# A change to a kernel

A Trainium2 kernel in raw Bass for eight cores. Each change is traced through the code before it is run; then its result is given, and at the end why.

## The inputs

From the reference program:

~~~python
D_MODEL = 1024
BATCH = 1
SEQ = 1024
DEPTH = 1
DEC_BATCH = 1
DEC_SEQ = 64
PAST_LEN = 1024
CHUNK = 64
HEAD_DIM = 64
N_HEADS = (D_MODEL // 2) // HEAD_DIM
ATT_DIM = N_HEADS * HEAD_DIM
CONV_DIM = D_MODEL // 2
CONV_W = 3
MIX_DIM = ATT_DIM + CONV_DIM
IN_DIM = 4 * ATT_DIM + N_HEADS + 4 * CONV_DIM
SPLIT_POINTS = (ATT_DIM, 2 * ATT_DIM, 3 * ATT_DIM, 4 * ATT_DIM, 4 * ATT_DIM + N_HEADS,
                4 * ATT_DIM + N_HEADS + CONV_DIM, 4 * ATT_DIM + N_HEADS + 2 * CONV_DIM,
                4 * ATT_DIM + N_HEADS + 3 * CONV_DIM)
Q_BLOCK = 128
ATTN_SCALE = HEAD_DIM ** -0.5
EPS = 1e-6
NEG = -1e30
kernel_name = "fox_shortconv_parallel_hybrid_step"
_drawn_inputs = setup_inputs
def setup_inputs(seed: int = 0) -> dict:
    key = jax.random.key(seed)
    ks = jax.random.split(key, 16)
    f32 = jnp.float32
    x_prompt = jax.random.normal(ks[0], (BATCH, SEQ, D_MODEL), f32)
    x_sample = jax.random.normal(ks[1], (DEC_BATCH, DEC_SEQ, D_MODEL), f32)
    cache_k = jax.random.normal(ks[2], (DEPTH, DEC_BATCH, PAST_LEN, N_HEADS, HEAD_DIM), f32)
    cache_v = jax.random.normal(ks[3], (DEPTH, DEC_BATCH, PAST_LEN, N_HEADS, HEAD_DIM), f32)
    cache_logf = jax.nn.log_sigmoid(3.0 + jax.random.normal(ks[4], (DEPTH, DEC_BATCH, PAST_LEN, N_HEADS), f32))
    state_conv = 0.5 * jax.random.normal(ks[5], (DEPTH, DEC_BATCH, CONV_W - 1, CONV_DIM), f32)
    norm_g = 1.0 + 0.01 * jax.random.normal(ks[6], (DEPTH, D_MODEL), f32)
    w_in = jax.random.normal(ks[7], (DEPTH, D_MODEL, IN_DIM), f32) * D_MODEL ** -0.5
    b_f = jax.random.uniform(ks[8], (DEPTH, N_HEADS), f32, minval=1.0, maxval=6.0)
    q_norm_g = 1.0 + 0.01 * jax.random.normal(ks[9], (DEPTH, HEAD_DIM), f32)
    k_norm_g = 1.0 + 0.01 * jax.random.normal(ks[10], (DEPTH, HEAD_DIM), f32)
    conv_w = jax.random.normal(ks[11], (DEPTH, CONV_W, CONV_DIM), f32) * CONV_W ** -0.5
    att_out_g = 1.0 + 0.01 * jax.random.normal(ks[12], (DEPTH, ATT_DIM), f32)
    conv_out_g = 1.0 + 0.01 * jax.random.normal(ks[13], (DEPTH, CONV_DIM), f32)
    w_out = jax.random.normal(ks[14], (DEPTH, MIX_DIM, D_MODEL), f32) * (0.5 * MIX_DIM ** -0.5)
    return {"x_prompt": x_prompt, "x_sample": x_sample, "cache_k": cache_k, "cache_v": cache_v,
            "cache_logf": cache_logf, "state_conv": state_conv, "norm_g": norm_g, "w_in": w_in,
            "b_f": b_f, "q_norm_g": q_norm_g, "k_norm_g": k_norm_g, "conv_w": conv_w,
            "att_out_g": att_out_g, "conv_out_g": conv_out_g, "w_out": w_out}
def setup_inputs(seed=0):
    import zlib
    import numpy as np
    out = dict(_drawn_inputs(seed))
    spreads = {}
    factors = {'cache_logf': 27.115,
     'state_conv': 9.285,
     'norm_g': 3.817,
     'q_norm_g': 8.0,
     'k_norm_g': 5.107,
     'att_out_g': 64.0,
     'conv_out_g': 64.0}
    for name, (base, spread) in spreads.items():
        noise = np.random.default_rng([zlib.crc32(name.encode()), seed]).standard_normal(out[name].shape)
        drawn = base * np.exp(spread * noise) if base else spread * noise
        out[name] = __import__('jax').numpy.asarray(drawn.astype(out[name].dtype))
    for name, factor in factors.items():
        out[name] = (out[name] * factor).astype(out[name].dtype)
    return out
~~~

## The kernel

This version passes the check below. Parts that the changes do not touch are left out, as marked.

~~~python
from contextlib import ExitStack
import concourse.bass as bass
from concourse import mybir
ALU = mybir.AluOpType
ACT = mybir.ActivationFunctionType
AX = mybir.AxisListType.X
F32 = mybir.dt.float32
F32R = mybir.dt.float32r
BF16 = mybir.dt.bfloat16
NCORES = 8
P = 128
DM = 1024
KD = DM // P
NH = 8
HD = 64
AD = NH * HD
CD = 512
CJ = CD // P
SEQ = 1024
NS = 64
QS = 10
PAST = 1024
PB = SEQ // P
OWN = PB - 1
NT = PB
NEW = PB
NB = 2 * PB + 1
EPS = 1e-6
HALO = 2
YC = P + QS
# ... lines 31 to 33 left out
KVF = 2 * AD + NH
CHUNKS = [(0, 320), (320, 640), (640, KVF)]
# ... lines 36 to 41 left out
NOUT = DM // P
OUT_ITEMS = [("z", 0), ("z", 1), ("z", 2), ("z", 3), ("a", 0), ("a", 1), ("a", 2), ("a", 3)]
SMALL = {}
for _name, _n in (("gx", KD), ("gq", 1), ("gk", 1), ("gk_row", HD), ("ga_g", CJ), ("gc_g", CJ), ("tap", CJ * 3), ("past", CJ * 2),
                  ("b_bc", NH), ("vis", NB), ("bias", NB)):
    SMALL[_name] = (sum(n for _, n in SMALL.values()), _n)
NSMALL = sum(n for _, n in SMALL.values())
TILES = list(range(PB))
# ... lines 50 to 61 stand in the diff
    with ctx:
        LIMIT = 229368
        def region(first, end=LIMIT):
            spot = [first]
            def put(name, shape, dt):
                size = 2 if dt == BF16 else 4
                for n in shape[1:]:
                    size *= n
                t = nc.alloc_sbuf_tensor_at(name, shape, dt, offset=spot[0])
                spot[0] += (size + 31) // 32 * 32
                assert spot[0] <= end, (name, spot[0], end)
                return t
            return put, spot
        put, spot = region(16512)
        squares_f = put("squares_f", [P, 2 * P], F32)
        ident, upto_f = squares_f[:, 0:P], squares_f[:, P:2 * P]
# ... lines 78 to 86 left out
        gx, gq, gk, gk_row, ga_g, gc_g, tap, past, b_bc, vis, bias = (small_f[:, c0:c0 + n] for c0, n in SMALL.values())
# ... lines 88 to 107 left out
        rden = put("rden", [P, NH + 1], F32)
        ho = put("ho", [P, KD, OC], F32)
        r_own = put("r_own", [P, OC], F32)
        own_at = spot[0]
        scratch = put("scratch", [P, KD * OC], F32)
        own_sq = scratch[:, :].rearrange("p (k n) -> p k n", k=KD)
        q_f = scratch[:, 0:CJ * YC].rearrange("p (j n) -> p j n", j=CJ)
        q_sq = scratch[:, CJ * YC:2 * CJ * YC].rearrange("p (j n) -> p j n", j=CJ)
        gates, _ = region(own_at, spot[0])
        gc = gates("gc", [P, CJ, YC], F32)
        ga = gates("ga", [P, CJ, YC], F32)
        z_at = spot[0]
        z = put("z", [P, CJ, YC], F32)
        masks_f = region(z_at, spot[0])[0]("masks_f", [P, MASKS], F32)
        z_inv = put("z_inv", [P, YC], F32)
        conv_at = spot[0]
        z_sq = put("z_sq", [P, CJ, YC], F32)
        conv, _ = region(conv_at, spot[0])
# ... lines 126 to 128 left out
        a_sq = region(conv_at, spot[0])[0]("a_sq", [P, CJ, YC], F32)
# ... lines 130 to 134 left out
        v_at = spot[0]
        v_sb = put("v_sb", [P, NT, AD], F32)
        k_fresh = region(v_at + K_NEW_IN * AD * 4, v_at + PB * AD * 4)[0]("k_fresh", [NS, AD], F32)
        keys_at = spot[0]
        k_sq = put("k_sq", [P, AD], F32)
        kn = put("kn", [P, 2, AD], F32)
        keys_end = spot[0]
# ... lines 142 to 148 stand in the diff
        put, spot = region(first)
        x_at = first + 2 * KD * KVF * 4
        w_hi = put("w_hi", [P, KD, KVF], F32R)
# ... lines 152 to 158 stand in the diff
        sel = put("sel", [P, NH, P], F32R)
        neg_ct = put("neg_ct", [P, NB * P], F32R)
        sums_at = spot[0]
        total = put("total", [P, NB, NH], F32)
        before = put("before", [P, NB, NH], F32)
# ... lines 164 to 166 left out
        sums_end = spot[0]
        pt_s = put("pt_s", [P, PB + 1, P], F32)
        prob = put("prob", [P, 2, SEQ], F32)
        pt = put("pt", [P, 2, PB, 2, P], F32)
        assert spot[0] <= x_at + KD * 2 * P * 4
# ... lines 172 to 176 left out
        assert spot[0] <= x_at + KD * 2 * P * 4
        put, spot = region(x_at + KD * 2 * P * 4)
        ckt = put("ckt", [P, CJ, PAST], F32)
        y_out = put("y_out", [P, NOUT, YC], F32)
        put, _ = region(sums_at, sums_end)
        y_sum = put("y_sum", [P, 3, YC], F32)
        ps = ctx.enter_context(nc.psum_tensor("ps", [P, 8, 512], F32))
        sem = lambda name: ctx.enter_context(nc.semaphore(name))
        consts_loaded = sem("consts_loaded")
        small_loaded = sem("small_loaded")
        x_first_loaded = [sem("x_first_loaded_0"), sem("x_first_loaded_1")]
# ... lines 188 to 194 stand in the diff
        cache_lf_loaded = sem("cache_lf_loaded")
        residual_loaded = sem("residual_loaded")
        k_stored = sem("k_stored")
        v_stored = sem("v_stored")
        lf_stored = sem("lf_stored")
# ... lines 200 to 214 left out
        w_low_made = sem("w_low_made")
# ... lines 216 to 231 left out
        own_normed = sem("own_normed")
# ... lines 233 to 244 left out
        z_normed = sem("z_normed")
        gates_made = sem("gates_made")
        z_gated = sem("z_gated")
# ... lines 248 to 259 left out
        den_inverted = sem("den_inverted")
        p_turned = sem("p_turned")
        p_taken_dve = sem("p_taken_dve")
        p_taken_act = sem("p_taken_act")
# ... lines 264 to 269 left out
        weighed = sem("weighed")
        att_put = sem("att_put")
# ... lines 272 to 290 left out
        def slot(b):
            return (b + RAW) % SLOTS
        def block(b):
            i = slot(b)
            return w_raw[:, i, 0:KD * P] if i < RAW else ring[:, i - RAW, :]
        def out_block(branch, n):
            return NOWN + OUT_ITEMS.index((branch, n // 2))
        def block_ready(b):
            return block_loaded[slot(b)], 16 * ((b + RAW) // SLOTS + (slot(b) >= RAW))
        def block_used(b):
            if b < NOWN:
                return block_made, b + 1
            branch, m = OUT_ITEMS[b - NOWN]
            return (out_z_made if branch == "z" else out_a_made), 2 * m + 2
        def own_cols(kind):
# ... lines 306 to 312 stand in the diff
        def x_raw(p):
            return (xr1 if p == 1 else xr0)[:, :].rearrange("p (k n) -> p k n", n=P)
        C_GROUPS = [(0, 4, True), (4, 8, True), (8, 12, False), (12, 16, True), (16, 17, False)]
        S_BANK = 5
        def c_taken(g):
# ... lines 318 to 320 left out
        def c_turned_at(g):
            s0, s1, _ = C_GROUPS[g]
# ... lines 323 to 326 left out
        def _(sp):
# ... lines 328 to 330 left out
                    sp.wait_ge(x_low_made, p if p > 2 else 1)
                sp.dma_start(x_raw(p), x_tiles[t]).then_inc(x_loaded[p % 2], 16)
            def load_x_part(p, k0, k1, loaded):
                sp.dma_start(x_raw(p)[:, k0:k1, :], x_tiles[TILES[p]][:, k0:k1, :]).then_inc(loaded, 16)
            def load_xt(p):
# ... lines 336 to 353 stand in the diff
                sp.dma_start(block(b), w_blocks[b]).then_inc(block_loaded[i], 16)
            sp.dma_start(small_f[:, :], small).then_inc(small_loaded, 16)
            load_w(0)
            load_x_part(0, 0, XK, x_first_loaded[0])
            load_x_part(1, 0, XK, x_first_loaded[1])
            load_w(1)
            load_x_part(0, XK, KD, x_loaded[0])
# ... lines 361 to 382 stand in the diff
                load_x(p + 1)
                load_block(3 * p)
                load_xt(p + 1)
                load_block(3 * p + 1)
# ... lines 387 to 391 left out
            for b in range(3 * LAST - 1, NOWN):
                load_block(b)
# ... lines 394 to 399 left out
            for b in range(NOWN, NOWN + 2):
                load_block(b)
            sp.wait_ge(chunk_made, 3 * NT)
            sp.dma_start(cv[:, :, :], cached_v).then_inc(cache_v_loaded, 16)
            load_block(NOWN + 2)
# ... lines 405 to 408 left out
            load_block(NOWN + 3)
# ... lines 410 to 415 left out
            for b in range(NOWN + 4, NOWN + NOUT):
                load_block(b)
            for j in range(0, NOUT, 2):
                sp.wait_ge(y_made, min(j + 2, NOUT - 1))
                if j + 2 == NOUT:
# ... lines 421 to 426 left out
            sp.wait_ge(y_stored, 16 * NOUT // 2)
        @program.scalar
        def _(act):
            def x_high(p):
                act.wait_ge(x_loaded[p % 2], 16 * (p // 2 + 1))
                if p >= 2:
                    act.wait_ge(chunk_made, 3 * (p - 1))
                k0 = XK if p < 2 else 0
                act.copy(x_view(p)[:, k0:KD, 0, :], x_raw(p)[:, k0:KD, :]).then_inc(x_high_made, 1)
            def x_first(p):
# ... lines 437 to 444 stand in the diff
                act.wait_ge(xt_loaded, 16 * (p + 1))
                act.activation(xt[:, :], xt[:, :], ACT.Square, accum_out=x_ss[:, t:t + 1]).then_inc(x_squared, 1)
                act.wait_ge(x_squared, p + 1)
                act.activation(x_rms[:, t:t + 1], x_ss[:, t:t + 1], ACT.Sqrt, scale=1.0 / DM, bias=eps_c[:, :]).then_inc(x_rooted, 1)
            def chunk_ready(p, c):
                act.wait_ge(chunk_made, chunks_made(p, c))
            def chunk_view(p, c):
                c0, c1 = CHUNKS[c]
                return ps[:, chunk_bank(p, c), 0:c1 - c0]
# ... lines 454 to 458 left out
            def square_b(p):
# ... lines 460 to 466 left out
                act.activation(v_sb[:, t, 0:V_B], bank[:, K_B:K_B + V_B], ACT.Copy, scale=x_inv[:, t:t + 1])
            def k_root(p):
# ... lines 469 to 471 left out
                act.activation(k_rms[:, t, :], k_ss[:, t, :], ACT.Sqrt, scale=1.0 / HD, bias=k_eps[:, t:t + 1]).then_inc(k_rooted, 1)
            def take_vf(p):
# ... lines 474 to 477 left out
                act.activation(v_sb[:, t, V_B:AD], bank[:, 0:V_C], ACT.Copy, scale=x_inv[:, t:t + 1])
                act.activation(fx[:, t, :], bank[:, V_C:V_C + NH], ACT.Copy, scale=x_inv[:, t:t + 1]).then_inc(vf_taken, 1)
            def kt_high(p):
# ... lines 481 to 483 left out
                if p == 0:
                    act.activation(kt_new[:, :, :], bank[:, :, 0:NS], ACT.Copy, scale=gk[:, :])
                for odd, (r, _) in enumerate(HALVES):
                    ins = act.copy(kt[r, odd:NH:2, t * P:(t + 1) * P], bank[r])
                ins.then_inc(kt_high_made, 1)
# ... lines 489 to 491 left out
            w_high(0, 0, W_FIRST)
            x_first(0)
            w_high(0, W_FIRST, KVF)
            x_first(1)
            w_high(1)
            x_high(0)
# ... lines 498 to 518 stand in the diff
            take_vf(1)
            tok(2)
            for p in range(2, LAST):
                if p > 2:
                    x_high(p + 1)
                square_a(p)
                if p == 4:
                    act.wait_ge(q_summed, 2)
                    for n in range(2):
                        act.activation(q_sq[:, 2 * n:2 * n + 2, :], ps[:, 6 + n, 0:2 * YC].rearrange("p (j n) -> p j n", n=YC), ACT.Sqrt,
                                       scale=1.0 / HD, bias=eps_c[:, :]).then_inc(q_rooted, 1)
# ... lines 530 to 538 left out
                tok(p + 1)
# ... lines 540 to 543 left out
                if p == 5:
                    act.wait_ge(q_scaled, 1)
                    for odd, (r, other) in enumerate(HALVES):
                        for to in (r, other):
                            ins = act.copy(qp_hi[to, odd:NH:2, :], q_f[r, :, 0:P])
                    ins.then_inc(q_high_made, 1)
# ... lines 550 to 560 left out
            act.activation(z_inv[:, :], ps[:, 7, 0:YC], ACT.Sqrt, scale=1.0 / CD, bias=eps_c[:, :]).then_inc(z_rooted, 1)
# ... lines 562 to 565 left out
            def take_c(g):
                s0, s1, _ = C_GROUPS[g]
# ... lines 568 to 581 left out
            def p_second(i):
                act.wait_ge(p_turned, 2 * i + 4)
                if i >= 4:
                    act.wait_ge(weighed, i // 2 - 1)
                act.copy(pt[:, i // 2 % 2, CJ:PB, i % 2, :], ps[:, 6, :].rearrange("p (b n) -> p b n", n=P)).then_inc(p_taken_act, 1)
            def att_high(j):
                act.wait_ge(att_put, j + 1)
# ... lines 589 to 592 left out
            act.activation(ga[:, :, :], ga[:, :, :], ACT.Silu).then_inc(gates_made, 1)
            act.activation(gc[:, :, :], gc[:, :, :], ACT.Silu).then_inc(gates_made, 1)
# ... lines 595 to 598 left out
            act.copy(pt_s[0:NS, NEW, :], ps[0:NS, 6, 0:P]).then_inc(p_taken_act, 1)
            soft(1)
            p_second(0)
            for i in range(2, NH):
                soft(i)
                if i == 2:
                    act.wait_ge(sample_weighed, 1)
                    act.wait_ge(sample_den_made, 1)
                    act.activation(o_s[:, :], ps[:, 2, 0:P], ACT.Copy, scale=rden[:, NH:NH + 1]).then_inc(o_taken, 1)
# ... lines 608 to 617 left out
            act.activation(a_inv[:, :], ps[:, 6, 0:YC], ACT.Sqrt, scale=1.0 / AD, bias=eps_c[:, :]).then_inc(a_rooted, 1)
        @program.gpsimd
        def _(pool):
# ... lines 621 to 626 left out
            pool.memset(head_ones[0:HD, 0:HD], 1.0).then_inc(pads_made, 1)
            pool.memset(head_ones[HD:P, HD:P], 1.0).then_inc(pads_made, 1)
            pool.wait_ge(pads_made, 7)
            pool.wait_ge(own_squared, 1)
            for n, half in enumerate((CJ, 2, 1)):
# ... lines 632 to 644 left out
            for n in range(NOUT - 1):
# ... lines 646 to 649 left out
        def _(dve):
            done = [0]
            def link(ins):
                done[0] += 1
                ins.then_inc(dve_chain, 1)
                dve.wait_ge(dve_chain, done[0])
            def x_low(p):
                dve.wait_ge(x_high_made, p + 1)
                v = x_view(p)
                ks = slice(XK if p < 2 else 0, KD)
                dve.tensor_tensor(v[:, ks, 1, :], x_raw(p)[:, ks, :], v[:, ks, 0, :].bitcast(F32), ALU.subtract).then_inc(x_low_made, 1)
            def x_first(p):
                dve.wait_ge(x_first_high, p + 1)
                v = x_view(p)
                dve.tensor_tensor(v[:, 0:XK, 1, :], x_raw(p)[:, 0:XK, :], v[:, 0:XK, 0, :].bitcast(F32), ALU.subtract).then_inc(x_first_low, 1)
# ... lines 665 to 671 stand in the diff
                dve.wait_ge(x_rooted, p + 1)
                dve.tensor_scalar(k_eps[:, t:t + 1], x_ss[:, t:t + 1], EPS / DM, EPS * EPS, ALU.mult, ALU.add)
                dve.reciprocal(x_inv[:, t:t + 1], x_rms[:, t:t + 1]).then_inc(x_inverted, 1)
            def k_sum(p):
                t = TILES[p]
                dve.wait_ge(k_squared, p + 1)
                dve.tensor_reduce(k_ss[:, t, :], k_sq[:, :].rearrange("p (h d) -> p h d", h=NH), AX, ALU.add).then_inc(k_summed, 1)
            def k_norm(p):
                t = TILES[p]
                heads = lambda a: a.rearrange("p (h d) -> p h d", d=HD)
# ... lines 682 to 685 left out
                na = K_A // HD
                for c, (h0, h1) in enumerate(((0, na), (na, NH))):
                    src = ps[:, chunk_bank(p, c), 0:(h1 - h0) * HD]
                    dve.tensor_tensor(heads(kn[:, p % 2, h0 * HD:h1 * HD]), heads(src),
                                      k_inv[:, t, h0:h1].unsqueeze(2).to_broadcast([P, h1 - h0, HD]), ALU.mult).then_inc(k_taken, 1)
                if t in (0, OWN):
# ... lines 692 to 694 left out
                    dve.tensor_tensor(heads(out[:, :]), heads(kn[0:r, p % 2, :]),
                                      gk_row[0:r, :].unsqueeze(1).to_broadcast([r, NH, HD]), ALU.mult).then_inc(k_gained, 1)
            def kt_low(p):
# ... lines 698 to 701 left out
                for odd, (r, other) in enumerate(HALVES):
                    ins = dve.tensor_tensor(kt[other, odd:NH:2, cols], bank[r], kt[r, odd:NH:2, cols].bitcast(F32), ALU.subtract)
                ins.then_inc(kt_low_made, 1)
            def take_block(b):
# ... lines 706 to 709 left out
                if kind in "qag":
                    to = {"q": q_f, "a": ga, "g": gc}[kind]
# ... lines 712 to 715 left out
                if kind == "h":
                    for to, c0, n in ((0, 0, HALO + P), (HALO + P, HALO + YC, HALO), (UC - QS + HALO, HALO + P, QS)):
                        ins = dve.tensor_tensor(u_sb[:, to:to + n], got[:, c0:c0 + n], c_sb[:, c0:c0 + n], ALU.mult)
                    ins.then_inc(block_taken, 1)
# ... lines 720 to 724 left out
                    link(dve.tensor_scalar(y_cv[:, :], u_sb[:, 0:UC], tap[:, j, 0:1], None, ALU.mult))
                    for n in (1, 2):
                        link(dve.scalar_tensor_tensor(out=y_cv[:, :], in0=u_sb[:, n:n + UC], scalar=tap[:, j, n:n + 1],
                                                      in1=y_cv[:, :], op0=ALU.mult, op1=ALU.add))
                if kind == "B":
# ... lines 730 to 741 stand in the diff
                link(dve.reciprocal(q_sq, q_sq))
                link(dve.tensor_tensor(q_f, q_f, q_sq, ALU.mult))
                for j in range(CJ):
                    for half in range(2):
                        r = slice(half * HD, (half + 1) * HD)
                        ins = dve.tensor_scalar(qs[r, j, half * QS:(half + 1) * QS], q_f[r, j, S0:YC], gq_new[r, :], None, ALU.mult)
                ins.then_inc(q_ready, 1)
                dve.tensor_scalar(q_f[:, :, 0:P], q_f[:, :, 0:P], gq_prompt[:, :], None, ALU.mult).then_inc(q_scaled, 1)
            dve.memset(eps_c[:, :], EPS).then_inc(consts_made, 1)
            dve.wait_ge(small_loaded, 16)
            w_lower(0, 0, W_FIRST)
            x_first(0)
            w_lower(0, W_FIRST, KVF)
            x_first(1)
            w_lower(1)
            x_low(0)
            w_lower(2)
            x_low(1)
# ... lines 760 to 775 stand in the diff
            dve.tensor_copy(mask_s_b[:, :], masks_f[:, P:P + NS])
            dve.tensor_copy(sel_s[:, :], masks_f[:, P + NS:MASKS]).then_inc(consts_made, 1)
# ... lines 778 to 783 stand in the diff
            take_block(1)
            tok(2)
            for p in range(2, LAST):
                b = OWN_AT[p][0]
                if p == 2:
# ... lines 789 to 794 left out
                else:
                    x_low(p + 1)
                    if p == 6:
                        dve.wait_ge(q_high_made, 1)
                        dve.wait_ge(pads_made, 7)
                        for odd, (r, _) in enumerate(HALVES):
                            ins = dve.tensor_tensor(qp_lo[r, odd:NH:2, :], q_f[r, :, 0:P], qp_hi[r, odd:NH:2, :].bitcast(F32),
                                                    ALU.subtract)
                        ins.then_inc(q_ready, 1)
# ... lines 804 to 808 left out
                tok(p + 1)
# ... lines 810 to 813 left out
            link(dve.tensor_tensor(fx[:, :, :], fx[:, :, :], b_bc[:, :].unsqueeze(1).to_broadcast([P, NT, NH]), ALU.add))
            link(dve.tensor_scalar(f2[:, :, :], fx[:, :, :], -1.0, None, ALU.mult))
# ... lines 816 to 820 left out
            dve.tensor_tensor(z[:, :, :], z[:, :, :], z_inv[:, :].unsqueeze(1).to_broadcast([P, CJ, YC]), ALU.mult).then_inc(z_normed, 1)
# ... lines 822 to 827 left out
            link(dve.tensor_tensor(f4[:, :, :], f4[:, :, :], f1[:, :, :], ALU.mult))
            link(dve.tensor_tensor(f3[:, :, :], f3[:, :, :], f4[:, :, :], ALU.add))
            dve.wait_ge(pads_made, 3)
            dve.scalar_tensor_tensor(out=lf[:, 0:PB, :], in0=fx[:, 0:PB, :], scalar=0.0, in1=f3[:, 0:PB, :], op0=ALU.min, op1=ALU.subtract)
# ... lines 832 to 838 left out
            link(dve.tensor_tensor(total[:, :, :], ps[:, 7, n:2 * n].rearrange("p (b h) -> p b h", h=NH),
                                   vis[:, :].unsqueeze(2).to_broadcast([P, NB, NH]), ALU.mult))
            link(dve.memset(before[:, 0:NEW + 2:NEW + 1, :], 0.0))
            for b in range(1, PB):
# ... lines 843 to 846 left out
            link(dve.tensor_tensor(before[:, :, :], before[:, :, :], bias[:, :].unsqueeze(2).to_broadcast([P, NB, NH]), ALU.subtract))
            link(dve.scalar_tensor_tensor(out=neg_c[:, :, :], in0=ps[:, 7, 0:n].rearrange("p (b h) -> p b h", h=NH), scalar=-1.0,
                                          in1=before[:, :, :], op0=ALU.mult, op1=ALU.subtract))
# ... lines 850 to 853 left out
            for half in range(2):
                first_of = sel_s[:, half * QS:P:QUAD].bitcast(F32)
                ins = dve.tensor_copy(sel[:, half:NH:2, :], first_of.unsqueeze(2).to_broadcast([P, CJ, P]))
            ins.then_inc(sel_made, 1)
            take_block(22)
            take_block(23)
            def take_c(g):
                s0, s1, _ = C_GROUPS[g]
# ... lines 862 to 868 left out
            def top(i):
                dve.wait_ge(scored, i + 2)
                s = score_bank(i)
                dve.tensor_reduce(neg_max[:, i:i + 1], ps[:, s:s + 2, :].rearrange("p b n -> p (b n)"), AX,
                                  ALU.max, negate=True).then_inc(max_made, 1)
            def invert_den(i):
                dve.wait_ge(exp_made, i + 2)
                dve.reciprocal(rden[:, i:i + 1], den[:, i:i + 1]).then_inc(den_inverted, 1)
            def p_first(i):
                dve.wait_ge(p_turned, 2 * i + 3)
                if i >= 4:
                    dve.wait_ge(weighed, i // 2 - 1)
                dve.tensor_copy(pt[:, i // 2 % 2, 0:CJ, i % 2, :], ps[:, 5, :].rearrange("p (b n) -> p b n", n=P)).then_inc(p_taken_dve, 1)
            def put_att(j):
                c0 = j % 2 * P
                dve.wait_ge(weighed, j + 1)
                link(dve.tensor_copy(rden_b[:, :], ps[:, 7, 2 * P + c0:3 * P + c0]))
                dve.tensor_tensor(att_t[:, j, 0:P], ps[:, 7, c0:c0 + P], rden_b[:, :], ALU.mult).then_inc(att_put, 1)
                dve.wait_ge(att_put, j + 1)
                dve.scalar_tensor_tensor(out=att_g[:, j, :], in0=att_t[:, j, :], scalar=ga_g[:, j:j + 1], in1=ga[:, j, :],
                                         op0=ALU.mult, op1=ALU.mult).then_inc(att_gated, 1)
            def put_z(n):
                dve.wait_ge(out_z_made, n + 1)
                dve.tensor_tensor(y_out[:, n, :], ps[:, Z_BANKS[n], 0:YC], y_out[:, n, :], ALU.add).then_inc(out_z_put, 1)
            take_c(3)
            take_c(0)
# ... lines 895 to 912 stand in the diff
                        r = slice(half * HD, (half + 1) * HD)
# ... lines 914 to 938 stand in the diff
            def finish(n):
                dve.wait_ge(out_a_made, n + 1)
                if n < NOUT - 1:
                    if n >= 3:
                        dve.wait_ge(y_made, n - 2)
                    dve.tensor_tensor(y_sum[:, n % 3, :], ps[:, A_BANKS[n], 0:YC], a_inv[:, :], ALU.mult).then_inc(y_normed, 1)
                else:
                    dve.wait_ge(y_made, n - 2)
                    link(dve.tensor_tensor(y_sum[:, n % 3, :], ps[:, A_BANKS[n], 0:YC], a_inv[:, :], ALU.mult))
                    dve.tensor_tensor(y_out[:, n, :], y_out[:, n, :], y_sum[:, n % 3, :], ALU.add).then_inc(y_last_made, 1)
            for n in range(NOUT):
                finish(n)
        @program.tensor
        def _(pe):
# ... lines 953 to 956 left out
            def chunk(p, c, k):
                c0, c1 = CHUNKS[c]
                x = x_view(p)
                w = slice(c0, c1)
                return product(ps[:, chunk_bank(p, c), 0:c1 - c0], x[:, k, 0, :], x[:, k, 1, :], w_hi[:, k, w], w_lo[:, k, w],
                               k == 0, k == KD - 1)
            def chunk_whole(p, c):
# ... lines 964 to 968 left out
                for k in range(KD):
                    m = chunk(p, c, k)
                m.then_inc(chunk_made, 1)
            def turn_k(p):
# ... lines 973 to 978 left out
                for j in range(CJ):
                    m = pe.transpose(ps[:, 5, j * P:(j + 1) * P], kn[:, p % 2, j * P:(j + 1) * P], ident)
                m.then_inc(k_turned, 1)
            def own_block(b):
                w = block(b).rearrange("p (k n) -> p k n", k=KD)
# ... lines 984 to 986 left out
                for k in range(KD):
                    m = pe.matmul(out, w[:, k, :], ho[:, k, cols], start=k == 0, stop=k == KD - 1)
                m.then_inc(block_made, 1)
            def own(b):
                if b == 0:
                    pe.wait_ge(own_normed, 1)
                elif b in (2, 3):
                    pe.wait_ge(k_taken, 4)
                elif b >= 4:
# ... lines 996 to 998 left out
            for n in range(WARM):
                pe.matmul(ps[:, 7, 0:P], ones_f[:, :], ones_f[:, :], start=True, stop=True)
            for k in range(KD):
                if k:
                    pe.wait_ge(w_low_made, k + 1)
                else:
                    pe.wait_ge(w_first_low, 1)
                for p in range(2):
                    if k == 0:
                        pe.wait_ge(x_first_low, p + 1)
                    elif k == XK:
                        pe.wait_ge(x_low_made, p + 1)
                    for c in range(3):
                        if k == 0 and p == 0 and c == 1:
                            pe.wait_ge(w_low_made, 1)
# ... lines 1014 to 1020 stand in the diff
            own(1)
            for p in range(2, LAST):
                b = OWN_AT[p][0]
                pe.wait_ge(x_low_made, p + 1)
                chunk_whole(p, 0)
# ... lines 1026 to 1060 left out
            def turn_c():
                turned = lambda s: neg_c2[:, s, :, :].rearrange("p h n -> p (h n)")
                pe.transpose(ps[0:2 * NH, 1, 0:P], turned(NB - 1), ident).then_inc(c_turned, 1)
                for n in range(CJ):
                    for g in range(CJ):
                        m = pe.matmul(ps[QUAD * g:QUAD * g + 2 * NH, 0, n * P:(n + 1) * P], turned(CJ * g + n), ident, start=True, stop=True)
# ... lines 1067 to 1072 left out
            pe.wait_ge(kt_low_made, PB)
# ... lines 1074 to 1078 left out
            def score_sample():
                for g in (4, 2, 3):
                    pe.wait_ge(*c_taken(g))
                for half in range(2):
                    c0 = (NEW + 1) * P + half * 512
                    pe.matmul(ps[:, S_BANK + half, :], sel_s[:, :], neg_ct[:, c0:c0 + 512], start=False, stop=True, skip_group_check=True)
# ... lines 1085 to 1089 left out
            def score(i):
                if i == 0:
                    pe.wait_ge(sel_made, 1)
                    pe.wait_ge(q_ready, 2)
                    pe.wait_ge(kt_low_made, PB)
                    pe.wait_ge(*c_taken(0))
                    pe.wait_ge(*c_taken(1))
                elif i == 1:
# ... lines 1098 to 1108 left out
            def turn_p(i):
                pe.wait_ge(exp_made, i + 2)
                for g in range(2):
                    if g:
                        pe.wait_ge(p_taken_act, i + 1)
                    elif i:
                        pe.wait_ge(p_taken_dve, i)
                    for n in range(CJ):
                        b = CJ * g + n
                        m = pe.transpose(ps[:, 5 + g, n * P:(n + 1) * P], prob[:, i % 2, b * P:(b + 1) * P], ident)
                    m.then_inc(p_turned, 1)
            def turn_sample():
                pe.wait_ge(exp_made, 1)
                for b in range(PB):
                    m = pe.transpose(ps[:, 2 if b < CJ else 7, b % CJ * P:(b % CJ + 1) * P], p_s[:, b * P:(b + 1) * P], ident)
                m.then_inc(p_turned, 1)
                pe.transpose(ps[0:NS, 6, 0:P], p_s[:, PAST:PAST + NS], ident).then_inc(p_turned, 1)
            def weigh_sample(part):
                pe.wait_ge(sample_p_taken, part + 1)
                if part == 0:
                    pe.wait_ge(cache_v_loaded, 16)
                for b in range(CJ * part, CJ * part + CJ):
                    for j in range(CJ):
                        rows_j = slice(j * QUAD, (j + 1) * QUAD)
                        pe.matmul(ps[rows_j, 2, 0:P], pt_s[:, b, rows_j], cv[:, b, j * P:(j + 1) * P], start=b == 0, stop=False)
                if part:
                    pe.wait_ge(p_taken_act, 1)
                    for j in range(CJ):
# ... lines 1137 to 1161 stand in the diff
                w = block(b).rearrange("p (i k n) -> p i k n", i=2, k=CJ)
                if k0 == 0:
                    pe.wait_ge(*block_ready(b))
                for k in range(k0, k1):
                    if branch == "a":
                        pe.wait_ge(att_gated, k + 1)
                    m = pe.matmul(ps[:, bank, 0:YC], w[:, n % 2, k, :], src[:, k, :], start=k == 0, stop=k == CJ - 1)
                if k1 == CJ:
                    m.then_inc(out_z_made if branch == "z" else out_a_made, 1)
            def out_z(n):
                bank = Z_BANKS[n]
                if n == 0:
                    pe.wait_ge(z_gated, 1)
                    pe.wait_ge(sample_put, 1)
                if bank == 2:
                    last = max([m for m in range(n) if Z_BANKS[m] == bank], default=-1)
                    if last >= 0:
                        pe.wait_ge(out_z_put, last + 1)
                else:
                    pe.wait_ge(exp_made, NH + 1 if bank == 3 else NH)
                project("z", n, bank, 0, CJ)
            def out_a_bank(n):
# ... lines 1184 to 1186 left out
                elif bank in Z_BANKS:
                    pe.wait_ge(out_z_put, max(m for m in range(NOUT) if Z_BANKS[m] == bank) + 1)
                elif bank == 5:
                    pe.wait_ge(p_taken_dve, NH)
                else:
                    pe.wait_ge(exp_made, NH + 1)
            score_sample()
# ... lines 1194 to 1201 stand in the diff
                    weigh_sample(1)
# ... lines 1203 to 1221 stand in the diff
                project("a", n, A_BANKS[n], 0, CJ - 1)
            pe.wait_ge(a_folded, CJ - 1)
            pe.wait_ge(p_taken_act, NH + 1)
            pe.matmul(ps[:, 6, 0:YC], ones_f[:, :], a_sq[:, 0, :], start=True, stop=True).then_inc(a_summed, 1)
            for n in range(EARLY):
                project("a", n, A_BANKS[n], CJ - 1, CJ)
            for n in range(EARLY, NOUT):
# ... lines 1229 to 1231 left out
_OUTS = [("y_t", (P, NOUT, YC)), ("k_own", (P, AD)), ("v_own", (P, AD)), ("lf_own", (P, NH)), ("k_new", (NS, AD)),
         ("v_new", (NS, AD)), ("lf_new", (NS, NH)), ("last_u", (P, CJ, 4))]
def kernel(**inputs):
# ... lines 1235 to 1241 left out
    def by_row_block(m):
        return np.ascontiguousarray(m.reshape(KD, P, -1).transpose(1, 0, 2))
# ... lines 1244 to 1246 left out
    outs = [by_row_block(a["w_out"][0][:, j * P:(j + 1) * P]) for j in range(NOUT)]
    for branch, m in OUT_ITEMS:
        rows = slice(CJ, KD) if branch == "z" else slice(0, CJ)
# ... lines 1250 to 1252 left out
    shared = {
        "w_kvf": by_row_block(np.concatenate([w[:, AD:3 * AD], w[:, f0:f0 + NH]], axis=1)),
        "w_blocks": np.stack(blocks).reshape(NOWN + NOUT, P, KD * P),
        "cached_kt": a["cache_k"][0, 0].reshape(PAST, CJ, P).transpose(2, 1, 0),
        "cached_v": a["cache_v"][0, 0].reshape(PB, P, AD).transpose(1, 0, 2),
        "cached_lf": a["cache_logf"][0, 0].reshape(PB, P, NH).transpose(1, 0, 2),
        "squares": np.concatenate([np.eye(P, dtype=np.float32), (q[:, None] <= q[None, :]).astype(np.float32)], axis=1),
    }
    gains = {
        "gx": a["norm_g"][0].reshape(KD, P).T, "gq": np.tile(a["q_norm_g"][0], 2)[:, None], "gk": np.tile(a["k_norm_g"][0], 2)[:, None],
        "gk_row": np.broadcast_to(a["k_norm_g"], (P, HD)), "ga_g": by_channel(a["att_out_g"])[:, :, 0],
        "gc_g": by_channel(a["conv_out_g"])[:, :, 0], "tap": by_channel(a["conv_w"][0]), "b_bc": np.broadcast_to(a["b_f"], (P, NH)),
# ... lines 1265 to 1275 left out
    for c in range(NCORES):
        tile_0 = x[0:P] if c == last_core else fresh
        order = [b for b in range(PB - 1) if b != c][c == last_core:] + [c]
# ... lines 1279 to 1289 left out
        seen = np.array([c == last_core] + [b <= c for b in order] + [True] * (NB - PB))
# ... lines 1291 to 1295 left out
        after = np.arange(NS)[None, :] > q0 + row[:, None] % QUAD % QS
# ... lines 1297 to 1310 left out
    heads = lambda m: m.reshape(1, 1, -1, NH, HD)
# ... lines 1312 to 1316 left out
~~~

## The check

Each version is built for the chip and then run in the instruction-level simulator with its race detector on. The run must end, and the outputs must be finite and agree with the reference within bounds. A version can fail by a data race, a semaphore race, a deadlock, NaN or inf, wrong values, a read of memory that it has not written, or a refusal by the build. The simulator fills memory that was never written with NaN and refuses most reads of bytes that still belong to an earlier tile.

## Change 1, to the kernel above

~~~diff
--- before.py
+++ after.py
@@ -50,12 +50,13 @@
 XK = 2
 W_FIRST = CHUNKS[0][1]
 HALVES = [(slice(0, HD), slice(HD, P)), (slice(HD, P), slice(0, HD))]
-WARM = 12
+WARM = 21
 QUAD = 32
 MASKS = P + NS + P
 K_NEW_IN = 6
 RAW = 3
 SLOTS = RAW + 4
+RAWS = RAW + 2
 def build(nc, x_tiles, x_rows, x_own, w_kvf, w_blocks, small, squares, masks, cached_kt, cached_v,
           cached_lf, y_t, k_own, v_own, lf_own, k_new, v_new, lf_new, last_u):
     ctx = ExitStack()
@@ -142,7 +143,8 @@
         w_raw = put("w_raw", [P, RAW, KVF], F32)
         ring_at = spot[0]
         ring = put("ring", [P, SLOTS - RAW, KD * P], F32)
-        early, _ = region(ring_at + KD * P * 4, spot[0])
+        early, _ = region(ring_at, spot[0])
+        w_raw_3 = early("w_raw_3", [P, KVF], F32)
         xr1 = early("xr1", [P, KD * P], F32)
         xo = early("xo", [P, KD, OC], F32)
         first = spot[0]
@@ -152,7 +154,10 @@
         w_lo = put("w_lo", [P, KD, KVF], F32R)
         xh = put("xh", [P, 2, KD * 2 * P], F32R)
         xr0 = put("xr0", [P, KD * P], F32)
+        xt_at = spot[0]
         xt = put("xt", [P, DM], F32)
+        w_raw_4 = region(xt_at)[0]("w_raw_4", [P, KVF], F32)
+        w_raws = [w_raw[:, n, :] for n in range(RAW)] + [w_raw_3[:, :], w_raw_4[:, :]]
         k_out = k_sq
         put, spot = region(first)
         cv = put("cv", [P, PB, AD], F32)
@@ -188,7 +193,7 @@
         x_loaded = [sem("x_loaded_0"), sem("x_loaded_1")]
         xt_loaded = sem("xt_loaded")
         xo_loaded = sem("xo_loaded")
-        raw_loaded = [sem(f"raw_loaded_{i}") for i in range(RAW)]
+        raw_loaded = [sem(f"raw_loaded_{i}") for i in range(RAWS)]
         block_loaded = [sem(f"block_loaded_{i}") for i in range(SLOTS)]
         cache_k_loaded = [sem("cache_k_loaded_0"), sem("cache_k_loaded_1")]
         cache_v_loaded = sem("cache_v_loaded")
@@ -306,7 +311,7 @@
             return slice(0, OC) if kind in "Ch" else slice(HALO, HALO + YC)
         def score_bank(i):
             return 3 if i % 2 else 0
-        Z_BANKS = [2, 2, 2, 2, 0, 1, 2, 3]
+        Z_BANKS = [2, 2, 2, 2, 2, 0, 1, 3]
         A_BANKS = [0, 1, 2, 3, 4, 5, 0, 1]
         def x_view(p):
             return xh[:, 1 - p % 2, :].rearrange("p (k s n) -> p k s n", s=2, n=P)
@@ -336,18 +341,23 @@
                 t = TILES[p]
                 if p:
                     sp.wait_ge(x_squared, p)
+                else:
+                    sp.wait_ge(w_low_made, RAWS)
                 sp.dma_start(xt[:, :], x_rows[t * P:(t + 1) * P, :]).then_inc(xt_loaded, 16)
             def load_w(k):
-                if k >= RAW:
-                    sp.wait_ge(w_low_made, k - RAW + 1)
-                sp.dma_start(w_raw[:, k % RAW, :], w_kvf[:, k, :]).then_inc(raw_loaded[k % RAW], 16)
+                if k >= RAWS:
+                    sp.wait_ge(w_low_made, k - RAWS + 1)
+                sp.dma_start(w_raws[k % RAWS], w_kvf[:, k, :]).then_inc(raw_loaded[k % RAWS], 16)
             def load_block(b):
                 i = slot(b)
                 if b >= SLOTS:
                     sp.wait_ge(*block_used(b - SLOTS))
                 elif i < RAW:
                     sp.wait_ge(w_low_made, KD)
+                elif i == RAW:
+                    sp.wait_ge(w_low_made, RAW + 1)
                 elif i == RAW + 1:
+                    sp.wait_ge(w_low_made, RAW + 1)
                     sp.wait_ge(x_low_made, 2)
                 elif i > RAW + 1:
                     sp.wait_ge(own_normed, 1)
@@ -361,22 +371,22 @@
             load_w(2)
             load_x_part(1, XK, KD, x_loaded[1])
             load_w(3)
+            load_w(4)
             sp.dma_start(xo[:, :, :], x_own).then_inc(xo_loaded, 16)
-            load_w(4)
+            load_w(5)
+            load_w(6)
+            load_w(7)
+            load_xt(0)
             sp.dma_start(squares_f[:, :], squares).then_inc(consts_loaded, 16)
             sp.dma_start(masks_f[:, :], masks).then_inc(consts_loaded, 16)
-            load_w(5)
-            load_xt(0)
-            load_w(6)
-            load_w(7)
             load_block(0)
+            load_block(1)
             load_x(2)
             load_xt(1)
-            load_block(1)
+            load_block(2)
+            load_block(3)
             load_xt(2)
             sp.dma_start(lf[:, NEW + 1:NB, :], cached_lf).then_inc(cache_lf_loaded, 16)
-            load_block(2)
-            load_block(3)
             load_block(4)
             for p in range(2, LAST):
                 load_block(3 * p - 1)
@@ -437,8 +447,8 @@
                 act.wait_ge(x_first_loaded[p], 16)
                 act.copy(x_view(p)[:, 0:XK, 0, :], x_raw(p)[:, 0:XK, :]).then_inc(x_first_high, 1)
             def w_high(k, c0=0, c1=KVF):
-                act.wait_ge(raw_loaded[k % RAW], 16 * (k // RAW + 1))
-                act.activation(w_hi[:, k, c0:c1], w_raw[:, k % RAW, c0:c1], ACT.Copy, scale=gx[:, k:k + 1]).then_inc(
+                act.wait_ge(raw_loaded[k % RAWS], 16 * (k // RAWS + 1))
+                act.activation(w_hi[:, k, c0:c1], w_raws[k % RAWS][:, c0:c1], ACT.Copy, scale=gx[:, k:k + 1]).then_inc(
                     w_high_made if c1 == KVF else w_first_high, 1)
             def tok(p):
                 t = TILES[p]
@@ -498,21 +508,20 @@
             w_high(2)
             x_high(1)
             w_high(3)
+            w_high(4)
             act.wait_ge(xo_loaded, 16)
             act.activation(own_sq, xo[:, :, :], ACT.Square).then_inc(own_squared, 1)
-            w_high(4)
-            w_high(5)
+            for k in range(5, KD):
+                w_high(k)
             act.wait_ge(own_summed, 1)
             act.activation(r_own[:, :], ps[:, 6, 0:OC], ACT.Sqrt, scale=1.0 / DM, bias=eps_c[:, :]).then_inc(own_rooted, 1)
             tok(0)
-            for k in range(6, KD):
-                w_high(k)
-            tok(1)
             square_a(0)
             square_b(0)
             x_high(2)
             k_root(0)
             take_vf(0)
+            tok(1)
             square_a(1)
             square_b(1)
             k_root(1)
@@ -665,7 +674,7 @@
             def w_lower(k, c0=0, c1=KVF):
                 high, low, n = (w_high_made, w_low_made, k + 1) if c1 == KVF else (w_first_high, w_first_low, 1)
                 dve.wait_ge(high, n)
-                dve.scalar_tensor_tensor(out=w_lo[:, k, c0:c1], in0=w_raw[:, k % RAW, c0:c1], scalar=gx[:, k:k + 1],
+                dve.scalar_tensor_tensor(out=w_lo[:, k, c0:c1], in0=w_raws[k % RAWS][:, c0:c1], scalar=gx[:, k:k + 1],
                                          in1=w_hi[:, k, c0:c1].bitcast(F32), op0=ALU.mult, op1=ALU.subtract).then_inc(low, 1)
             def tok(p):
                 t = TILES[p]
@@ -730,12 +739,11 @@
                     dve.tensor_tensor(z[:, j, 0:P], got[:, 0:P], y_cv[:, 0:P], ALU.mult)
                     dve.tensor_tensor(z[:, j, S0:YC], got[:, S0:YC], y_cv[:, UC - QS:UC], ALU.mult).then_inc(block_taken, 1)
                     dve.wait_ge(block_taken, b + 1)
-            def own_norm(k0, k1):
-                for k in range(k0, k1):
+            def own_norm():
+                for k in range(KD):
                     ins = dve.scalar_tensor_tensor(out=ho[:, k, :], in0=xo[:, k, :], scalar=gx[:, k:k + 1], in1=r_own[:, :],
                                                    op0=ALU.mult, op1=ALU.mult)
-                if k1 == KD:
-                    ins.then_inc(own_normed, 1)
+                ins.then_inc(own_normed, 1)
             def q_norm():
                 dve.wait_ge(pads_made, 3)
                 dve.wait_ge(q_rooted, 2)
@@ -760,16 +768,12 @@
             w_lower(3)
             link(dve.tensor_scalar(gq_new[:, :], gq[:, :], HD ** -0.5, None, ALU.mult))
             dve.tensor_tensor(gq_prompt[:, :], gq_new[:, :], gk[:, :], ALU.mult)
-            for k in range(4, 6):
+            for k in range(4, KD):
                 w_lower(k)
             dve.wait_ge(own_rooted, 1)
             link(dve.reciprocal(r_own[:, :], r_own[:, :]))
-            own_norm(0, 3)
-            w_lower(6)
-            own_norm(3, KD)
-            w_lower(7)
+            own_norm()
             tok(0)
-            tok(1)
             dve.wait_ge(consts_loaded, 32)
             dve.tensor_copy(ident_b[:, :], ident)
             dve.tensor_copy(future_b[:, :], masks_f[:, 0:P])
@@ -778,6 +782,7 @@
             k_sum(0)
             x_low(2)
             k_norm(0)
+            tok(1)
             k_sum(1)
             k_norm(1)
             take_block(0)
@@ -895,18 +900,25 @@
             take_c(1)
             top_sample()
             top(0)
+            top(1)
             dve.wait_ge(exp_made, 1)
             dve.reciprocal(rden[:, NH:NH + 1], den[:, NH:NH + 1]).then_inc(sample_den_made, 1)
             dve.wait_ge(p_turned, 1)
             for half, bank in enumerate((2, 7)):
                 dve.tensor_copy(pt_s[:, CJ * half:CJ * half + CJ, :], ps[:, bank, :].rearrange("p (b n) -> p b n", n=P)).then_inc(
                     sample_p_taken, 1)
-            top(1)
             invert_den(0)
             p_first(0)
             for i in range(2, NH):
                 top(i)
                 invert_den(i - 1)
+                if i == 2:
+                    dve.wait_ge(gates_made, 2)
+                    dve.wait_ge(z_normed, 1)
+                    for j in range(CJ):
+                        ins = dve.scalar_tensor_tensor(out=z[:, j, :], in0=z[:, j, :], scalar=gc_g[:, j:j + 1], in1=gc[:, j, :],
+                                                       op0=ALU.mult, op1=ALU.mult)
+                    ins.then_inc(z_gated, 1)
                 if i == 3:
                     dve.wait_ge(o_turned, 1)
                     for half in range(2):
@@ -914,25 +926,19 @@
                         src = ps[r, 2, P:2 * P].rearrange("p (j n) -> p j n", n=QUAD)
                         ins = dve.tensor_copy(att_t[r, :, S0:YC], src[:, :, half * QS:(half + 1) * QS])
                     ins.then_inc(sample_put, 1)
-                    dve.wait_ge(gates_made, 2)
-                    dve.wait_ge(z_normed, 1)
-                    for j in range(CJ):
-                        ins = dve.scalar_tensor_tensor(out=z[:, j, :], in0=z[:, j, :], scalar=gc_g[:, j:j + 1], in1=gc[:, j, :],
-                                                       op0=ALU.mult, op1=ALU.mult)
-                    ins.then_inc(z_gated, 1)
-                if i in (4, 6):
+                p_first(i - 1)
+                if i in (5, 7):
                     put_att(i // 2 - 2)
-                p_first(i - 1)
                 if i == 4:
                     dve.wait_ge(residual_loaded, 16)
                 if i >= 4:
                     put_z(i - 4)
             invert_den(NH - 1)
+            p_first(NH - 1)
+            put_z(4)
             put_att(2)
-            p_first(NH - 1)
-            for n in range(4, 7):
+            for n in range(5, NOUT):
                 put_z(n)
-            put_z(7)
             put_att(3)
             dve.wait_ge(a_rooted, 1)
             link(dve.reciprocal(a_inv[:, :], a_inv[:, :]))
@@ -1014,7 +1020,7 @@
                         m = chunk(p, c, k)
                         if k == KD - 1:
                             m.then_inc(chunk_made, 1)
-                if k == 3:
+                if k == 5:
                     pe.wait_ge(own_folded, 3)
                     pe.matmul(ps[:, 6, 0:OC], ones_f[:, :], own_sq[:, 0, :], start=True, stop=True).then_inc(own_summed, 1)
             own(0)
@@ -1137,25 +1143,22 @@
                         rows_j = slice(j * QUAD, (j + 1) * QUAD)
                         m = pe.matmul(ps[rows_j, 2, 0:P], pt_s[0:NS, NEW, rows_j], v_sb[0:NS, 0, j * P:(j + 1) * P], start=False, stop=True)
                     m.then_inc(sample_weighed, 1)
-            def weigh(p, part):
-                if part == 0:
-                    pe.wait_ge(p_taken_dve, 2 * p + 2)
-                    if p >= 2:
-                        pe.wait_ge(att_put, p - 1)
-                    pe.wait_ge(den_inverted, 2 * p + 2)
-                    for n, (r, _) in enumerate(HALVES):
-                        i = 2 * p + n
-                        pe.matmul(ps[r, 7, (2 + p % 2) * P:(3 + p % 2) * P], rden[:, i:i + 1].to_broadcast([P, HD]), ident,
-                                  start=True, stop=True)
-                else:
-                    pe.wait_ge(p_taken_act, 2 * p + 3)
+            def weigh(p):
+                pe.wait_ge(p_taken_dve, 2 * p + 2)
+                pe.wait_ge(p_taken_act, 2 * p + 3)
+                if p >= 2:
+                    pe.wait_ge(att_put, p - 1)
+                pe.wait_ge(den_inverted, 2 * p + 2)
+                for n, (r, _) in enumerate(HALVES):
+                    i = 2 * p + n
+                    pe.matmul(ps[r, 7, (2 + p % 2) * P:(3 + p % 2) * P], rden[:, i:i + 1].to_broadcast([P, HD]), ident,
+                              start=True, stop=True)
                 cols = slice(p % 2 * P, (p % 2 + 1) * P)
-                for b in range(CJ * part, CJ * part + CJ):
+                for b in range(PB):
                     for n, (r, _) in enumerate(HALVES):
                         m = pe.matmul(ps[r, 7, cols], v_sb[:, b, p * P + n * HD:p * P + (n + 1) * HD], pt[:, p % 2, b, n, :],
                                       start=b == 0, stop=b == PB - 1)
-                if part:
-                    m.then_inc(weighed, 1)
+                m.then_inc(weighed, 1)
             def project(branch, n, bank, k0, k1):
                 b = out_block(branch, n)
                 src = z if branch == "z" else att_g
@@ -1194,8 +1197,8 @@
             score(0)
             score(1)
             turn_sample()
+            turn_p(0)
             weigh_sample(0)
-            turn_p(0)
             for i in range(2, NH):
                 score(i)
                 if i == 2:
@@ -1203,19 +1206,19 @@
                 elif i == 3:
                     pe.wait_ge(o_taken, 1)
                     pe.transpose(ps[:, 2, P:2 * P], o_s[:, :], ident).then_inc(o_turned, 1)
-                if i >= 3:
-                    weigh((i - 3) // 2, (i - 3) % 2)
+                if i in (4, 6):
+                    weigh(i // 2 - 2)
                 if i >= 4:
-                    out_z(i - 4)
+                    out_z(i - 3)
                 turn_p(i - 1)
-            weigh(2, 1)
-            out_z(4)
+                if i == 3:
+                    out_z(0)
+            weigh(2)
             out_z(5)
             turn_p(NH - 1)
             out_z(6)
             out_z(7)
-            weigh(3, 0)
-            weigh(3, 1)
+            weigh(3)
             EARLY = 3
             for n in range(EARLY):
                 out_a_bank(n)
~~~

### Trace

1. The hunks, in the diff's order.
   - Constants: `WARM` 12 to 21; new `RAWS = 5`.
   - SBUF: `early` starts at `ring_at`; `w_raw_3` is put ahead of `xr1` and `xo`; `w_raw_4` lies over `xt`; `w_raws` lists five buffers.
   - `raw_loaded` has five semaphores; `Z_BANKS` becomes `[2, 2, 2, 2, 2, 0, 1, 3]`.
   - SP: waits in `load_xt`, `load_w`, `load_block`; new load order.
   - ACT: `w_high` order; `tok(0)` and `tok(1)` later.
   - DVE: `w_lower`, one whole `own_norm`, `tok(1)` later; in attention `top(1)`, `z_gated`, `p_first`, `put_att`, `put_z` move.
   - PE: own sum at `k == 5`; `weigh(p)` whole; `turn_p(0)` before `weigh_sample(0)`; `out_z(i - 3)` and a separate `out_z(0)`.

2. Does the ring area hold the new buffers? KVF is 2*512 + 8 = 1032, so a raw row is 4128 B. The ring has 16384 B. `w_raw_3` takes 0..4128 and `xr1` 4128..8224. `xo` follows; the column slices for kind "h" reach HALO + YC + HALO = 142, so with OC = 142 it takes 4544 B, to 12768. It fits.
   Blocks: slot(0) = 3 covers 0..4096 and waits `w_low_made` 4, the last reader of `w_raw_3` (only k = 3 has k % 5 == 3). slot(1) = 4 covers 4096..8192 and waits `w_low_made` 4 and `x_low_made` 2. slot(2) = 5 includes 32 B of `xr1`; SP has already passed `x_low_made` 2 for block 1, and `own_normed` covers `xo`. Closed.

3. `w_raw_4` is 4128 B over `xt` of 4096 B: who owns the last 32 B? Offsets from `first`: 66048 for the weights, 16384 for `xh`, 4096 for `xr0`, so `xt` is 86528..90624 and the tail ends at 90656. In the later layout `ckt` is 74240..90624 and `y_out` 90624..95040, which already reaches further, so space is not at stake. The tail meets only `y_out`, filled much later, and SP passes `w_low_made` 8 at block 4. `load_xt(0)` waits `w_low_made` 5, after w_lower(4). Closed.

4. Do the raw loads turn over correctly? k = 5 goes to buffer 0 after `w_low_made` 1 and is awaited as `raw_loaded[0]` 32; k = 6 and 7 wait 2 and 3. ACT runs w_high(4), then waits `xo_loaded`, which SP issues before `load_w(5)`. The PE's k = 5 wait on `own_folded` depends on `own_squared`, which needs nothing from that PE step. No cycle here.

5. The later `tok(1)`: `load_xt(1)` needs `x_squared` 1 from tok(0). ACT's x_high(2) needs `chunk_made` 3 and `load_x(2)`, issued before `load_xt(1)`. DVE runs k_sum(0), x_low(2), k_norm(0), then tok(1), and ACT's k_root(0) precedes its tok(1). `load_block(2)` before `load_xt(2)` needs `own_normed`, independent of both. The hidden bodies of `square_a` and `k_root` are not printed; nothing printed blocks.

6. Attention start. `turn_p(0)` first group writes bank 5 after `exp_made` 2; its second waits `p_taken_act` 1, the ACT copy of bank 6 from `turn_sample`. `top(1)` before the sample copies needs `scored` 3, and score(1) precedes `turn_sample`. No cycle.

7. Bank waits for the new `Z_BANKS`: n = 5 and 6 use banks 0 and 1 after `exp_made` 8, that is soft(6), the last even head. n = 7 uses bank 3 after 9. n = 0..4 share bank 2, each waiting for the one before it: `pe.wait_ge(out_z_put, last + 1)`. For n = 1, last = 0, so the wait is `out_z_put` 1.

8. Can out_z(1) get that increment? PE by trips:
   - i = 3: score(3), the `o_s` transpose, turn_p(2), out_z(0).
   - i = 4: score(4), weigh(0), out_z(1), turn_p(3).

   `out_z_put` 1 comes only from `put_z(0)`. On DVE, `if i >= 4: put_z(i - 4)` first runs at i = 4, and that trip now reads top(4), invert_den(3), `p_first(i - 1)` = p_first(3), the residual wait, put_z(0).

9. What does p_first(3) wait for? `dve.wait_ge(p_turned, 2 * i + 3)` is 9. `p_turned` gets two from `turn_sample`, then two from each `turn_p`: turn_p(0) gives 3 and 4, turn_p(1) 5 and 6, turn_p(2) 7 and 8. The ninth comes from the first group of turn_p(3). On the PE, turn_p(3) stands after out_z(1) in trip 4, behind its wait.
   So PE waits in out_z(1) for put_z(0); DVE waits in p_first(3) for turn_p(3); each lies behind the other in its own stream.

10. Is there an escape? `out_z_put` is 0 until a put_z, and no printed DVE line before p_first(3) issues one. The wait belongs to the PE's own stream, and the Trainium skill's big-picture page says each engine has its own instruction stream and program counter, synchronised only through semaphores; the skill's note that the PE may pull LDWEIGHTS ahead does not move transposes or their increments past it. In the old code out_z(1) stood at i = 5, after turn_p(3) at i = 4, so the shift from i - 4 to i - 3 made the cycle.

11. Does anything earlier in trip 4 already fail? score(4) waits lie partly in omitted lines. weigh(0) needs `p_taken_dve` 2, `p_taken_act` 3 and `den_inverted` 2: p_first(1) ran in DVE trip 2, p_second(1) follows turn_p(1), and invert_den(1) ran in DVE trip 2. All come earlier. `z_gated` and `sample_put` for out_z(0) come from DVE trips 2 and 3, which need only turn_p(1), turn_p(2) and `o_turned`. For p_first(2) in trip 3, turn_p(2) precedes out_z(0) on the PE, so the machine reaches trip 4.

12. Weighing: the SBUF overlays and bank reuse close, and no race was found on the way. The cycle between out_z(1) and p_first(3) is on every schedule and stops PE and DVE in the fifth head's trip. The forecast is a deadlock.

Verdict before the run: it deadlocks (chance of passing: 2 in 100).

### Result

The version deadlocked.

~~~text
DeadlockException: Deadlock detected!
simulate(): machine quiescent with 8 timeline(s) still parked — deadlock:
  Core 0: PE waits for DVE, DVE waits for PE.
  Core 0: PE is stuck at I-2293 (EventSemaphore, just before kernel.py:1171): out_z_put (Sem205) is 0 and must be >= 1. DVE I-1064 (TensorTensor, kernel.py:897) would add 1, but comes 2 instructions after I-1061, where DVE is stuck; 7 more instructions would add to it.
  Core 0: DVE is stuck at I-1061 (TensorCopy, kernel.py:886): p_turned (Sem189) is 8 and must be >= 9. PE I-2303 (Matmult, kernel.py:1124) would add 1, but comes 9 instructions after I-2293, where PE is stuck; 9 more instructions would add to it.
  Core 0: PL is stuck at I-621 (TensorTensor, kernel.py:649): a_squared (Sem200) is 0 and must be >= 2. ACT I-568 (Activation, kernel.py:598) would add 1, but comes 6 instructions after I-559, where ACT is stuck; 3 more instructions would add to it.
  Core 0: ACT is stuck at I-559 (TensorCopy, kernel.py:595): p_turned (Sem189) is 8 and must be >= 10. PE I-2303 (Matmult, kernel.py:1124) would add 1, but comes 9 instructions after I-2293, where PE is stuck; 9 more instructions would add to it.
  Core 0: SP is stuck at I-266 (DMACopy, kernel.py:364): out_z_made (Sem204) is 1 and must be >= 2. PE I-2297 (Matmult, kernel.py:1171) would add 1, but comes 4 instructions after I-2293, where PE is stuck; 6 more instructions would add to it.
~~~

## Trying a fix

Steps 8 to 10 found this fault. The PE line, `out_z_put` 0 of 1, is out_z(1); the DVE line, `p_turned` 8 of 9, is p_first(3). The repair can put put_z(0) ahead of that wait; moving each trip's put_z keeps the new `out_z(i - 3)` and also covers out_z(2) to out_z(4).

~~~diff
--- before.py
+++ after.py
@@ -927,11 +927,11 @@
                         ins = dve.tensor_copy(att_t[r, :, S0:YC], src[:, :, half * QS:(half + 1) * QS])
                     ins.then_inc(sample_put, 1)
-                p_first(i - 1)
-                if i in (5, 7):
-                    put_att(i // 2 - 2)
                 if i == 4:
                     dve.wait_ge(residual_loaded, 16)
                 if i >= 4:
                     put_z(i - 4)
+                p_first(i - 1)
+                if i in (5, 7):
+                    put_att(i // 2 - 2)
             invert_den(NH - 1)
             p_first(NH - 1)
~~~

put_z(0) now needs out_z(0), issued in PE trip 3, and no longer turn_p(3), so out_z(1) gets its count and turn_p(3) follows. In trips 5 to 7, put_z(1) to put_z(3) need the preceding trip's projection, and top(i) needs score(i), which stands before out_z(i - 3). The last put_z and put_att calls find their producers too. No space or count changes. The risk is a second fault behind the first, in the left-out lines or the retimed SBUF overlays. Chance of passing: 85 in 100.

The patched version failed with a data race.

~~~text
PsumBankConflict: PSUM bank conflict (core 0): DVE READ(ps) and the earlier PE WRITE(ps) both use PSUM bank 7, partitions 0-31, and nothing orders them: the earlier instruction is PE instruction #1030 and engine DVE is only synchronized with PE instructions through #1014. Two engines may not access one 2048-byte PSUM bank within the same 32-partition quadrant at the same time, reads included and whether or not their bytes overlap (here partitions 0-63 on PE and 0-127 on DVE): the bank is one single-ported RAM per partition and the hardware does not arbitrate. On trn2 the NEFF runs to completion and NRT reports TRAINIUM_NC_ERROR_TYPE_PSUM_COLLISION (NRT_EXEC_COMPLETED_WITH_ERR, code 1004), a colliding read can return corrupted data and a colliding Activation or DVE write is mostly dropped; measured for every pairing of a PE write, an Activation read or write and a DVE read or write in one block, clean across quadrants and across banks. Order the two with a semaphore wait, or put them on different banks. (neuron-cc's scheduler fences such pairs, in a pass concourse does not run; Tile s
~~~

### A second try, on top of the first

The first fault is gone: the run went past its cycle, and a race that the cycle had hidden now shows. The message, cut at its end, names a DVE read of bank 7 on all partitions and a PE write on partitions 0-63: very likely put_att(0) against the first half of weigh(1). The change made both sides late. Before it, put_att(0) stood ahead of p_first(3), so the `p_taken_dve` 4 in weigh(1) covered its reads. Now put_att(0) follows p_first(4), and `if p >= 2` gives weigh(1) no wait on `att_put`. The other columns do not help, since the conflict is per bank. weigh(2) and weigh(3) have the same gap against put_att(1) and put_att(2). Each needs the full count, `att_put` p; a wait there keeps the changed DVE order.

~~~diff
--- before.py
+++ after.py
@@ -1147,6 +1147,6 @@
                 pe.wait_ge(p_taken_dve, 2 * p + 2)
                 pe.wait_ge(p_taken_act, 2 * p + 3)
-                if p >= 2:
-                    pe.wait_ge(att_put, p - 1)
+                if p:
+                    pe.wait_ge(att_put, p)
                 pe.wait_ge(den_inverted, 2 * p + 2)
                 for n, (r, _) in enumerate(HALVES):
~~~

att_put p follows both bank 7 reads of put_att(p - 1), so weigh(p) can no longer meet them. No new cycle is found: put_att(0) needs weigh(0) and the first group of turn_p(4), both ahead of weigh(1); put_att(1) needs turn_p(6), ahead of weigh(2); put_att(2) needs weigh(2), turn_p(7) and out_z(4), ahead of weigh(3). A further race in left-out lines remains the risk. Chance of passing: 87 in 100.

The patched version passed the check.

The run confirms both hunks together in the simulator; the patched version was not run on a chip. The first hunk alone ended in the race, and the second alone had no run. Both faults are cured, and the early projections stay. Given up: `p_first(i - 1)` now also waits behind `put_z(i - 4)`, and `weigh(p)` no longer overlaps `put_att(p - 1)`, which one bank never allowed. The second try wrongly says that the cycle had hidden the reported race and that change 1 alone made it. In change 1 `put_att(0)` and `put_att(1)` still stood ahead of `put_z(1)` and `put_z(3)`, whose counts `out_z(2)` and `out_z(4)` await before `weigh(1)` and `weigh(2)`. The first hunk moved those `put_z` calls ahead of `put_att` and so took away that order. Only `put_att(2)` against `weigh(3)` was already open in change 1. The pair in the message is read from its bank and partitions, since the message names no source lines.

## Why change 1 failed

The rule is in the code: two in-order streams must not each wait for a count raised later in the other. Before the change `turn_p(3)` preceded `out_z(1)`. By the skill's overview page engines synchronise only through semaphores, so a chip would hang too (not run).

The second rule is the skill's PSUM page: two engines need an order per bank and quadrant, whatever the columns. Before change 1, `put_att` ahead of `p_first` gave it. In change 1, `put_att` ahead of `put_z` still gave it for `weigh(1)` and `weigh(2)`, but nothing printed gave it for `weigh(3)`.

The trace in hindsight. The forecast was right. Steps 7 to 10 decided it: bank 2 is reused, `out_z_put` has one source, `p_first(3)` needs 9 and `turn_p(3)` lies behind `out_z(1)`.

Two side claims do not hold as written. Step 11's "need only" is too narrow: DVE trips 2 and 3 also wait for `scored`, `exp_made`, `gates_made` and `z_normed`, all met before the stop. Step 12's "bank reuse close" is too wide, since no step follows bank 7. By the printed waits, the failing version already left `put_att(2)` unordered against `weigh(3)`; the deadlock came first. The first try's forecast named a second fault as a risk but did not see that moving `put_z` ahead of `put_att` took away the order of `put_att` 0 and 1 against `weigh` 1 and 2.

Recounted: raw row 1032 * 4 = 4128 B, `xo` 8 * 142 * 4 = 4544 B, `p_turned` 2 + 3 * 2 = 8. Step 5 left the hidden bodies of `square_a` and `k_root` open, and step 11 left the omitted waits of score(4) open; PE stopping in `out_z(1)` with `p_turned` at 8 shows that both were passed. The pass of the patched version fits the overlay findings of steps 2 and 3 in the simulator.

To carry over. When a consumer is issued one trip earlier, as `out_z` is here, list for its bank-reuse wait the instruction that raises the count, then every wait ahead of that instruction on its own engine, and check that none needs something the first engine issues after the moved consumer. When a reader of a bank moves behind an instruction whose count used to cover it, as `put_att` moved behind `p_first` and then behind `put_z`, check whether another count raised after the reader is still awaited ahead of the bank's next writer. If none is, add such a wait; the reader's own count serves.
